# A change to a kernel

A Trainium2 kernel in Tile. Each change is traced through the code before it is run; then its result is given, and at the end why.

## The inputs

From the reference program:

~~~python
D_MODEL = 1024
BATCH = 1
SEQ = 256
DEPTH = 2
CHUNK = 64
N_MIXERS = 2
D_FF = 2816
S5_WIDTH = D_MODEL
S5_GROUP_CH = 16
S5_GROUPS = S5_WIDTH // S5_GROUP_CH
S5_STATE = 64
DT_MIN = 0.001
DT_MAX = 0.1
GMLP_BLOCK = 128
GMLP_WIDTH = D_MODEL
GMLP_HEADS = 8
GMLP_HEAD_CH = GMLP_WIDTH // GMLP_HEADS
DN_ALPHA = (2.0 * DEPTH) ** 0.25
DN_BETA = (8.0 * DEPTH) ** -0.25
LN_EPS = 1e-5
N_S5_LAYERS = (DEPTH + 1) // 2
N_GMLP_LAYERS = DEPTH // 2
kernel_name = "hybrid_s5_gmlp_macaron_deepnorm"
~~~

The reference program's inputs, by name, type and shape:

~~~text
x: float32 [1, 256, 1024]
ln_g: float32 [2, 3, 1024]
ln_b: float32 [2, 3, 1024]
ffn_w_in: float32 [2, 2, 1024, 5632]
ffn_w_out: float32 [2, 2, 2816, 1024]
s5_w_in: float32 [1, 1024, 1024]
s5_a_re: float32 [1, 64, 64]
s5_a_im: float32 [1, 64, 64]
s5_log_dt: float32 [1, 64]
s5_b_re: float32 [1, 64, 64, 16]
s5_b_im: float32 [1, 64, 64, 16]
s5_c_re: float32 [1, 64, 16, 64]
s5_c_im: float32 [1, 64, 16, 64]
s5_d: float32 [1, 1024]
s5_w_glu: float32 [1, 1024, 1024]
s5_b_glu: float32 [1, 1024]
s5_w_out: float32 [1, 1024, 1024]
g_w_in: float32 [1, 1024, 2048]
g_b_in: float32 [1, 2048]
g_ln_g: float32 [1, 1024]
g_ln_b: float32 [1, 1024]
g_w_s: float32 [1, 8, 128, 128]
g_b_s: float32 [1, 8, 128]
g_w_out: float32 [1, 1024, 1024]
~~~

## The kernel

This version passes the check below.

~~~python
import math
from contextlib import ExitStack
import concourse.bass as bass
import concourse.tile as tile
from concourse import mybir
from concourse.masks import make_identity
from concourse._compat import with_exitstack
F32 = mybir.dt.float32
F32R = mybir.dt.float32r
I32 = mybir.dt.int32
AF = mybir.ActivationFunctionType
ALU = mybir.AluOpType
PSUM = bass.MemoryType.PSUM
P = 128
D = 1024
KD = D // P
SEQ = 256
DFF = 2816
FC = 256
NCH = DFF // FC
ALPHA = math.sqrt(2.0)
EPS = 1e-5
HEADS = 8
PAIRS = 32
CT = 8
T = 4
NS = SEQ // T
TWO_PI = (6.28125, 0.0019350051879882812, 3.019916050561733e-07)
LN2 = (0.693359375, -2.12194440e-4)
ROUND = 1.5 * 2.0 ** 23
SUB = 2048
SUBS = (("ffn", 0, 0), ("s5", 0, 1), ("ffn", 0, 2), ("ffn", 1, 0), ("gmlp", 1, 1), ("ffn", 1, 2))
N_SPLIT = 5
N_RAW = 3
N_Q = 6
N_SMALL = 18
class Stream:
    def __init__(self, nc, raw_pool, split_pool):
        self.nc, self.raw_pool, self.split_pool = nc, raw_pool, split_pool
        self.specs, self.raws, self.parts = [], {}, {}
        self.n_loaded = self.n_split = self.n_done = 0
        self.background = []
        self.limit = None
    def add(self, *parts):
        self.specs.append(parts)
        return len(self.specs) - 1
    def load(self):
        i = self.n_loaded
        raw = self.raw_pool.tile([P, SUB], F32, tag="raw", name=f"raw{i}")
        for dst, src in self.specs[i]:
            self.nc.sync.dma_start(out=dst(raw), in_=src)
        self.raws[i] = raw
        self.n_loaded += 1
    def next_block(self):
        i = self.n_split
        if i == self.n_loaded:
            self.load()
        raw = self.raws.pop(i)
        hi = self.split_pool.tile([P, SUB], F32R, tag="hi", name=f"hi{i}")
        lo = self.split_pool.tile([P, SUB], F32R, tag="lo", name=f"lo{i}")
        self.parts[i] = (hi, lo)
        self.n_split += 1
        return raw, hi, lo
    def split(self, pieces=1, eng=None):
        nc = self.nc
        eng = eng or [nc.vector]
        raw, hi, lo = self.next_block()
        w = SUB // pieces
        for p in range(pieces):
            s = slice(p * w, (p + 1) * w)
            nc.scalar.copy(hi[:, s], raw[:, s])
            eng[p % len(eng)].tensor_tensor(lo[:, s], raw[:, s], hi[:, s].bitcast(F32), op=ALU.subtract)
    def split_slowly(self):
        nc = self.nc
        raw, hi, lo = self.next_block()
        nc.scalar.copy(hi, raw)
        def rest(s):
            nc.vector.tensor_tensor(lo[:, s], raw[:, s], hi[:, s].bitcast(F32), op=ALU.subtract)
        return [lambda s=slice(p, p + SUB // 2): rest(s) for p in (0, SUB // 2)]
    def fill(self):
        end = len(self.specs) if self.limit is None else self.limit
        while self.n_loaded < end and self.n_loaded - self.n_split < N_RAW:
            self.load()
    def tick(self, n=1, pieces=1, eng=None):
        while n and self.n_split < len(self.specs) and self.n_split - self.n_done < N_SPLIT:
            self.split(pieces, eng)
            self.fill()
            n -= 1
        if self.background:
            self.background.pop(0)()
    def get(self, i):
        while self.n_split <= i:
            assert self.n_split - self.n_done < N_SPLIT
            self.tick()
        return self.parts[i]
    def done(self, i):
        self.parts.pop(i)
        self.n_done += 1
@with_exitstack
def hybrid(ctx: ExitStack, tc: tile.TileContext, a: dict, out: bass.AP, subs=SUBS):
    nc = tc.nc
    pool = lambda name, bufs, **kw: ctx.enter_context(tc.tile_pool(name=name, bufs=bufs, **kw))
    const = pool("const", 1)
    raw_p = pool("raw", N_RAW)
    split_p = pool("split", N_SPLIT)
    xt_p = pool("xt", 1)
    g_p = pool("g", 2)
    gt_p = pool("gt", 7)
    ln_p = pool("ln", 1)
    st_p = pool("st", 2)
    mm_p = pool("mm", 4, space=PSUM)
    acc_p = pool("acc", 4, space=PSUM)
    ident = const.tile([P, P], F32, name="ident")
    make_identity(nc, ident)
    zero = const.tile([P, P], F32R, name="zero")
    nc.gpsimd.memset(zero.bitcast(F32), 0.0)
    mhalf = const.tile([P, 1], F32, name="mhalf")
    nc.gpsimd.memset(mhalf, -0.5)
    h = [const.tile([P, D], F32, name=f"h{t}") for t in range(2)]
    xt = xt_p.tile([P, 2, 2, KD, P], F32R, name="xt")
    xth, xtl = ([xt[:, t, j] for t in range(2)] for j in range(2))
    ws = Stream(nc, raw_p, split_p)
    def transpose_split(src, hi, lo, n, perm=False):
        ps = mm_p.tile([P, 512], F32, tag="mm", name="tps")
        for j in range(n):
            nc.tensor.transpose(ps[:, j * P:(j + 1) * P], src[:, j * P:(j + 1) * P], ident)
        v = ps[:, :n * P].rearrange("p (n t) -> p n t", n=n)
        if perm:
            v = v.rearrange("p n (k t) -> p n t k", t=T)
            hi, lo = (x.rearrange("p n (t k) -> p n t k", t=T) for x in (hi, lo))
        nc.scalar.copy(hi, v)
        nc.vector.tensor_tensor(lo, v, hi.bitcast(F32), op=ALU.subtract)
    def make_xt(t, perm=False):
        for g in range(2):
            s = slice(4 * g, 4 * g + 4)
            transpose_split(h[t][:, 512 * g:512 * g + 512], xth[t][:, s], xtl[t][:, s], 4, perm)
    def mm3(ps, xh, xl, wh, wl, start, stop):
        nc.tensor.matmul(ps, xh, wh, start=start, stop=False)
        nc.tensor.matmul(ps, xh, wl, start=False, stop=False)
        nc.tensor.matmul(ps, xl, wh, start=False, stop=stop)
    def mm3t(ps, wh, wl, k, start, stop):
        xh, xl = (xt[:, :, j, k] for j in range(2))
        nc.tensor.matmul(ps, wh, xh, start=start, stop=False)
        nc.tensor.matmul(ps, wh, xl, start=False, stop=False)
        nc.tensor.matmul(ps, wl, xh, start=False, stop=stop)
    def load_ln(li, si, eng):
        g = ln_p.tile([P, D], F32, tag="gam", name="gam")
        b = ln_p.tile([P, D], F32, tag="bet", name="bet")
        eng.dma_start(out=g, in_=a["ln_g"][li, si:si + 1, :].broadcast_to([P, D]))
        eng.dma_start(out=b, in_=a["ln_b"][li, si:si + 1, :].broadcast_to([P, D]))
        return g, b
    def rstd_of(mv, eps):
        rstd = st_p.tile([P, 2], F32, tag="rstd", name="rstd")
        nc.gpsimd.tensor_scalar(rstd[:, 0:1], mv[:, 1:2], eps, 1.0, op0=ALU.add, op1=ALU.mult)
        nc.gpsimd.tensor_tensor(rstd[:, 1:2], rstd[:, 0:1], mhalf, op=ALU.pow)
        return rstd[:, 1:2]
    def normalize(dst, src, mv, rstd, g, b):
        for n in range(2):
            s = slice(512 * n, 512 * n + 512)
            nc.vector.scalar_tensor_tensor(src[:, s], in0=src[:, s], scalar=mv[:, 0:1], in1=g[:, s], op0=ALU.subtract, op1=ALU.mult)
        for n in range(2):
            s = slice(512 * n, 512 * n + 512)
            nc.vector.scalar_tensor_tensor(dst[:, s], in0=src[:, s], scalar=rstd, in1=b[:, s], op0=ALU.mult, op1=ALU.add)
    def layernorm(t, acc, gb, hscale, eps):
        r = ln_p.tile([P, D], F32, tag="r", name="r", bufs=2)
        st = st_p.tile([P, 2, 6], F32, tag="bst", name="bst")
        for n in range(2):
            s = slice(512 * n, 512 * n + 512)
            nc.vector.scalar_tensor_tensor(r[:, s], in0=h[t][:, s], scalar=hscale, in1=acc[n], op0=ALU.mult, op1=ALU.add)
            nc.vector.bn_stats(st[:, n], r[:, s])
        mv = st_p.tile([P, 2], F32, tag="mv", name="mv")
        nc.vector.bn_aggr(mv, st)
        normalize(h[t], r, mv, rstd_of(mv, eps), *gb)
    def add_cols(w, col, width):
        ids = []
        for kh in range(2):
            src = w[512 * kh:512 * kh + 512, col:col + width].rearrange("(k p) n -> p k n", p=P)
            ids.append(ws.add((lambda raw: raw.rearrange("p (k n) -> p k n", k=4), src)))
        return ids
    def add_rows(w, row):
        src = w[row:row + 256, :].rearrange("(k p) n -> p k n", p=P)
        return ws.add((lambda raw: raw.rearrange("p (k n) -> p k n", k=2), src))
    def in_mm(ids, t, ps, ks):
        for k in ks:
            wh, wl = ws.get(ids[k // 4])
            s = slice(512 * (k % 4), 512 * (k % 4) + 512)
            mm3(ps, xth[t][:, k], xtl[t][:, k], wh[:, s], wl[:, s], k == 0, k == KD - 1)
    def done(ids):
        for i in ids:
            ws.done(i)
    def new_acc():
        return [acc_p.tile([P, 512], F32, tag="acc", name="acc") for _ in range(2)]
    def close(li, si, acc, blocks, mm, hscale, eps, first, last):
        gb = load_ln(li, si, nc.sync if first else nc.gpsimd)
        for t in range(2):
            for j, b in enumerate(blocks):
                for n, kt in [(0, 0), (0, 1), (1, 0), (1, 1)]:
                    mm(j, t, n, kt, acc[t][n])
                if t == 1:
                    ws.done(b)
                    if j == 0:
                        ws.tick(1, 2, [nc.gpsimd, nc.vector])
                elif j < len(blocks) - 1:
                    ws.tick()
            if t == 1 and not last:
                make_xt(0, next_kind[li, si] == "s5")
                ws.tick(1, 2, [nc.gpsimd, nc.vector])
            layernorm(t, acc[t], gb, hscale, eps)
            if last:
                for n in range(2):
                    s = slice(512 * n, 512 * n + 512)
                    (nc.sync, nc.scalar)[n].dma_start(out=out[0, P * t:P * t + P, s], in_=h[t][:, s])
    def plan_ffn(li, fi, fine):
        w_in, w_out = a["ffn_w_in"][li, fi], a["ffn_w_out"][li, fi]
        ids = {"in": {}, "out": {}}
        def add_in(c):
            ids["in"][c] = []
            for kh in range(2):
                parts = []
                step = 2 if fine and c == 0 else 4
                for k in range(0, 4, step):
                    for g in range(2):
                        col = g * DFF + c * FC
                        row = 512 * kh + P * k
                        src = w_in[row:row + P * step, col:col + FC].rearrange("(k p) n -> p k n", p=P)
                        dst = lambda raw, g=g, k=k, step=step: raw.rearrange("p (k g n) -> p k g n", k=4, g=2)[:, k:k + step, g, :]
                        parts.append((dst, src))
                ids["in"][c].append(ws.add(*parts))
        add_in(0)
        add_in(1)
        for c in range(2, NCH):
            add_in(c)
            ids["out"][c - 2] = add_rows(w_out, (c - 2) * FC)
        for c in (NCH - 2, NCH - 1):
            ids["out"][c] = add_rows(w_out, c * FC)
        return ids
    def ffn(ids, li, si, first, last):
        acc = [None, None]
        gts = {}
        pend = []
        def new_gt(c, m):
            if (c, m) not in gts:
                gts[c, m] = gt_p.tile([P, 2, SEQ], F32R, tag="gt", name="gt")
            return gts[c, m]
        def finish_g():
            while pend:
                c, t, g = pend.pop(0)
                ps = mm_p.tile([P, 2, P], F32, tag="mm", name="tps")
                for m in range(2):
                    nc.tensor.transpose(ps[:, m], g[:, m * P:(m + 1) * P], ident)
                for m in range(2):
                    hi, lo = (new_gt(c, m)[:, j, P * t:P * t + P] for j in range(2))
                    nc.scalar.copy(hi, ps[:, m])
                    nc.vector.tensor_tensor(lo, ps[:, m], hi.bitcast(F32), op=ALU.subtract)
        def in_act(c, t, ps):
            sgg = g_p.tile([P, 2, FC], F32, tag="sgg", name="sgg")
            sg, g = sgg[:, 0], sgg[:, 1]
            nc.scalar.activation(sg, ps[:, :FC], AF.Silu)
            nc.vector.tensor_tensor(g, ps[:, FC:], sg, op=ALU.mult)
            pend.append((c, t, g))
        def step_in(c, t):
            ps = mm_p.tile([P, 512], F32, tag="mm", name="ips")
            in_mm(ids["in"][c], t, ps, range(4))
            if t:
                finish_g()
            ws.tick()
            in_mm(ids["in"][c], t, ps, range(4, KD))
            in_act(c, t, ps)
            if t == 1:
                done(ids["in"][c])
            ws.tick()
        def chunk_in(c):
            for m in range(2):
                ps = mm_p.tile([P, 2, SEQ], F32, tag="mm", name="ips")
                for g in range(2):
                    for k in range(KD):
                        wh, wl = ws.get(ids["in"][c][k // 4])
                        s = slice(512 * (k % 4) + FC * g + P * m, 512 * (k % 4) + FC * g + P * m + P)
                        mm3t(ps[:, g], wh[:, s], wl[:, s], k, k == 0, k == KD - 1)
                    if (m, g) == (1, 1):
                        done(ids["in"][c])
                    if g:
                        act_t(c, m, ps)
                    if (m, g) == (0, 1):
                        finish_g()
                    ws.tick()
        def act_t(c, m, ps):
            sgg = g_p.tile([P, 2, SEQ], F32, tag="sgg", name="sgg")
            sg, g = sgg[:, 0], sgg[:, 1]
            x = new_gt(c, m)
            nc.scalar.activation(sg, ps[:, 0], AF.Silu)
            nc.vector.tensor_tensor(g, ps[:, 1], sg, op=ALU.mult)
            nc.scalar.copy(x[:, 0], g)
            nc.vector.tensor_tensor(x[:, 1], g, x[:, 0].bitcast(F32), op=ALU.subtract)
        def start_in():
            i = ids["in"][0]
            ps = [mm_p.tile([P, 512], F32, tag="mm", name="ips") for _ in range(2)]
            make_xt(0)
            ws.tick(1, 4)
            in_mm(i, 0, ps[0], range(4))
            make_xt(1)
            ws.tick(1, 4)
            in_mm(i, 1, ps[1], range(4))
            in_mm(i, 0, ps[0], range(4, KD))
            in_mm(i, 1, ps[1], range(4, KD))
            ws.tick(2)
            for t in range(2):
                in_act(0, t, ps[t])
            done(i)
        def mm_out(c, t, n, kt, ps):
            gh, gl = (gts[c, kt][:, j, P * t:P * t + P] for j in range(2))
            wh, wl = ws.get(ids["out"][c])
            s = slice(D * kt + 512 * n, D * kt + 512 * n + 512)
            mm3(ps, gh, gl, wh[:, s], wl[:, s], c == 0 and kt == 0, c == NCH - 1 and kt == 1)
        def step_out(c, t):
            if c == 0:
                acc[t] = new_acc()
            for kt in range(2):
                for n in range(2):
                    mm_out(c, t, n, kt, acc[t][n])
            if t == 1:
                ws.done(ids["out"][c])
            ws.tick()
        if first:
            start_in()
            chunk_in(1)
        else:
            step_in(0, 0)
            step_in(1, 0)
            make_xt(1)
            step_in(0, 1)
            step_in(1, 1)
        for c in range(2, NCH):
            chunk_in(c)
            if c < NCH - 1:
                step_out(c - 2, 0)
                step_out(c - 2, 1)
        c0 = NCH - 3
        close(li, si, acc, [ids["out"][c] for c in range(c0, NCH)], lambda j, t, n, kt, ps: mm_out(c0 + j, t, n, kt, ps),
              2 * ALPHA, 4 * EPS, first, last)
    def close_mixer(ids, li, si, operand, hscale, eps, first, last):
        def mm(j, t, n, kt, ps):
            wh, wl = ws.get(ids[j])
            k = 2 * j + kt
            s = slice(D * kt + 512 * n, D * kt + 512 * n + 512)
            mm3(ps, *operand(k, t), wh[:, s], wl[:, s], k == 0, k == KD - 1)
        acc = [new_acc(), new_acc()]
        for t in range(2):
            for n, kt in [(0, 0), (0, 1), (1, 0), (1, 1)]:
                mm(0, t, n, kt, acc[t][n])
        ws.done(ids[0])
        ws.tick()
        close(li, si, acc, ids[1:], lambda j, *args: mm(j + 1, *args), hscale, eps, first, last)
    def plan_gmlp():
        cols = [add_cols(a["g_w_in"][0], c, 512) for c in (1024, 1536, 0, 512)]
        return cols, [add_rows(a["g_w_out"][0], 256 * b) for b in range(4)]
    def load_gmlp(pool):
        row = lambda ap: ap.broadcast_to([P, ap.shape[-1]])
        b_v = pool.tile([P, D], F32, name="b_v")
        nc.gpsimd.dma_start(out=b_v, in_=row(a["g_b_in"][0:1, D:2 * D]))
        vg = pool.tile([P, D], F32, name="vg")
        nc.gpsimd.dma_start(out=vg, in_=row(a["g_ln_g"][0:1, :]))
        vb = pool.tile([P, D], F32, name="vb")
        nc.gpsimd.dma_start(out=vb, in_=row(a["g_ln_b"][0:1, :]))
        b_u = load_column(pool, a["g_b_in"][0, 0:D], "b_u")
        b_s = pool.tile([P, HEADS, P], F32, name="b_s")
        nc.gpsimd.dma_start(out=b_s.rearrange("p h i -> p (h i)"), in_=row(a["g_b_s"].rearrange("o h i -> o (h i)")))
        w_s = pool.tile([P, HEADS, P], F32, name="w_s")
        nc.gpsimd.dma_start(out=w_s, in_=a["g_w_s"][0].rearrange("h i j -> i h j"))
        w_st = pool.tile([P, HEADS, P], F32, name="w_st")
        return b_v, vg, vb, b_u, b_s, w_s, w_st
    def prepare_gmlp(par):
        w_s, w_st = par[5:]
        for q in range(2):
            ps = mm_p.tile([P, 512], F32, tag="mm", name="wps")
            for j in range(4):
                nc.tensor.transpose(ps[:, j * P:(j + 1) * P], w_s[:, 4 * q + j], ident)
            nc.scalar.copy(w_st[:, 4 * q:4 * q + 4], ps.rearrange("p (h i) -> p h i", h=4))
        nc.gpsimd.memset(w_st[64:128, :, 0:64], 0.0)
    def gmlp(plan, par, pool, li, si, first, last):
        cols, rows = plan
        b_v, vg, vb, b_u, b_s, _, w_st = par
        v = [pool.tile([P, D], F32, name=f"v{t}") for t in range(2)]
        u = [pool.tile([P, SEQ], F32, name=f"u{h}") for h in range(HEADS)]
        def step_v(c, t):
            ps = mm_p.tile([P, 512], F32, tag="mm", name="zps")
            in_mm(cols[c], t, ps, range(4))
            ws.tick()
            in_mm(cols[c], t, ps, range(4, KD))
            if t == 1:
                done(cols[c])
            ws.tick()
            return c, t, ps
        def act_v(c, t, ps):
            z = v[t][:, 512 * c:512 * c + 512]
            nc.vector.tensor_tensor(z, ps, b_v[:, 512 * c:512 * c + 512], op=ALU.add)
            nc.scalar.activation(z, z, AF.Gelu_apprx_tanh)
        def step_u(hd):
            ids = cols[2 + hd // 4]
            ps = mm_p.tile([P, SEQ], F32, tag="mm", name="zps")
            for k in range(KD):
                wh, wl = ws.get(ids[k // 4])
                s = slice(512 * (k % 4) + P * (hd % 4), 512 * (k % 4) + P * (hd % 4) + P)
                mm3t(ps, wh[:, s], wl[:, s], k, k == 0, k == KD - 1)
            nc.scalar.activation(u[hd], ps, AF.Gelu_apprx_tanh, bias=b_u[:, hd:hd + 1])
            if hd % 4 == 3:
                done(ids)
            ws.tick()
        def norm_v(t):
            st = st_p.tile([P, 2, 6], F32, tag="bst", name="bst")
            for n in range(2):
                nc.vector.bn_stats(st[:, n], v[t][:, 512 * n:512 * n + 512])
            mv = st_p.tile([P, 2], F32, tag="mv", name="mv")
            nc.vector.bn_aggr(mv, st)
            normalize(v[t], v[t], mv, rstd_of(mv, EPS), vg, vb)
        def spatial(hd):
            ps = mm_p.tile([P, 2, 2, P], F32, tag="mm", name="sps")
            for j in range(2):
                for t in range(2):
                    nc.tensor.matmul(ps[:, j, t], v[t][:, (hd + j) * P:(hd + j + 1) * P], w_st[:, hd + j], start=True, stop=True)
            for j in range(2):
                us = u[hd + j].rearrange("p (t i) -> p t i", t=2)
                x = g_p.tile([P, 2, P], F32, tag="sgg", name="x")
                nc.vector.tensor_tensor(x, ps[:, j], b_s[:, hd + j].unsqueeze(1).broadcast_to([P, 2, P]), op=ALU.add)
                nc.vector.tensor_tensor(us, us, x, op=ALU.mult)
        gated = []
        def split_g(hd):
            x = (gt_p if hd < 7 else g_p).tile([P, 2, SEQ], F32R, tag="gt" if hd < 7 else "sgg", name="gated")
            nc.scalar.copy(x[:, 0], u[hd])
            nc.vector.tensor_tensor(x[:, 1], u[hd], x[:, 0].bitcast(F32), op=ALU.subtract)
            gated.append(x)
        pend = [step_v(0, 0), step_v(1, 0)]
        make_xt(1)
        for x in pend:
            act_v(*x)
        norm_v(0)
        for c in range(2):
            act_v(*step_v(c, 1))
        norm_v(1)
        for hd in range(HEADS):
            step_u(hd)
            if hd >= 4:
                spatial(2 * hd - 8)
                for x in range(2):
                    split_g(2 * hd - 8 + x)
        close_mixer(rows, li, si, lambda k, t: [gated[k][:, j, P * t:P * t + P] for j in range(2)], ALPHA, EPS, first, last)
    def load_column(pool, src, name):
        t = pool.tile([P, CT], F32, name=name)
        with nc.allow_non_contiguous_dma(reason="1024 values, transposed"):
            nc.sync.dma_start(out=t, in_=src.rearrange("(j p) -> p j", p=P))
        return t
    def plan_s5():
        cols = [add_cols(a["s5_w_in"][0], c, 512) for c in (0, 512)]
        glu = [add_rows(a["s5_w_glu"][0], 256 * b) for b in range(4)]
        return cols, glu, [add_rows(a["s5_w_out"][0], 256 * b) for b in range(4)]
    def prepare_s5(sm, qp, dram):
        V, G = nc.vector, nc.gpsimd
        MUL, ADD, SUB = ALU.mult, ALU.add, ALU.subtract
        small = lambda name: sm.tile([P, PAIRS], F32, tag="sm", name=name, bufs=N_SMALL)
        big = lambda name, shape: qp.tile(shape, F32, tag="q", name=name)
        over = lambda x, n: x.unsqueeze(len(x.shape)).broadcast_to([*x.shape, n])
        def tt(e, o, x, y, op):
            e.tensor_tensor(o, x, y, op=op)
            return o
        def ts(e, o, x, s1, op0, s2, op1):
            e.tensor_scalar(o, x, s1, s2, op0=op0, op1=op1)
            return o
        load = nc.sync.dma_start
        m4 = sm.tile([P, PAIRS], F32, name="m4")
        val, zs = {}, []
        res = {"m4": m4, "rows": dram.tile([CT, P, 2, 4, P], F32, name="rows"), "tc": dram.tile([CT, P, D], F32, name="tc")}
        def loads():
            val["raw"] = sm.tile([PAIRS, 2, P], F32, tag="s5t", name="s5a")
            for j, nm in enumerate(("s5_a_re", "s5_a_im")):
                load(out=val["raw"][:, j], in_=a[nm][0].rearrange("(q g) p -> q (g p)", g=2))
            val["ldt"] = small("ldt")
            with nc.allow_non_contiguous_dma(reason="64 values"):
                for g in range(2):
                    src = a["s5_log_dt"].rearrange("o (q g) -> g o q", g=2)[g]
                    load(out=val["ldt"][64 * g:64 * g + 64, :], in_=src.broadcast_to([64, PAIRS]))
            res["d"] = load_column(sm, a["s5_d"][0], "s5d")
            res["bg"] = load_column(sm, a["s5_b_glu"][0], "s5bg")
        def exp(x, name):
            k, r, o = small("ek"), small("er"), small(name)
            e = [small("ee") for _ in range(2)]
            ts(G, x, x, -170.0, ALU.max, 170.0, ALU.min)
            ts(G, k, x, 1.0 / math.log(2.0), MUL, ROUND, ADD)
            ts(G, k, k, -ROUND, ADD, 1.0, MUL)
            ts(G, r, k, -LN2[0], MUL, 0.0, ADD)
            tt(G, r, x, r, ADD)
            ts(G, o, k, -LN2[1], MUL, 0.0, ADD)
            tt(G, r, r, o, ADD)
            ts(G, o, r, 1.0 / 5040.0, MUL, 1.0 / 720.0, ADD)
            for n in (120.0, 24.0, 6.0, 2.0, 1.0, 1.0):
                tt(G, o, o, r, MUL)
                ts(G, o, o, 1.0 / n, ADD, 1.0, MUL)
            ts(G, r, k, -126.0, ALU.max, 127.0, ALU.min)
            tt(G, k, k, r, SUB)
            for j, part in enumerate((r, k)):
                ts(G, e[j], part, 127.0, ADD, ROUND, ADD)
            val[name], val["e"] = o, e
        def exp_end(name):
            for e in val["e"]:
                V.tensor_scalar(e.bitcast(I32), e.bitcast(I32), 23, None, op0=ALU.logical_shift_left)
                tt(G, val[name], val[name], e, MUL)
        def turn_a():
            ps = mm_p.tile([P, 512], F32, tag="mm", name="aps")
            for j in range(2):
                nc.tensor.transpose(ps[:, PAIRS * j:PAIRS * j + PAIRS], val["raw"][:, j], ident[:PAIRS, :PAIRS])
            for j, nm in enumerate(("ar", "ai")):
                val[nm] = small(nm)
                nc.scalar.copy(val[nm], ps[:, PAIRS * j:PAIRS * j + PAIRS])
            exp(val["ldt"], "dt")
        def angle():
            exp_end("dt")
            th, n, x = tt(G, small("th"), val["ai"], val["dt"], MUL), small("n"), small("x")
            ts(G, n, th, 1.0 / (2.0 * math.pi), MUL, ROUND, ADD)
            ts(G, n, n, -ROUND, ADD, 1.0, MUL)
            for part in TWO_PI:
                ts(G, x, n, -part, MUL, 0.0, ADD)
                tt(G, th, th, x, ADD)
            ts(G, th, th, 3.1415925, ALU.min, -3.1415925, ALU.max)
            val["th"] = th
        def magnitude():
            exp(tt(G, small("adr"), val["ar"], val["dt"], MUL), "mag")
        def sines():
            cs, sn = small("cs"), small("sn")
            nc.scalar.activation(cs, val["th"], AF.Sin, scale=0.5)
            nc.scalar.activation(sn, val["th"], AF.Sin)
            val["cs"], val["sn"] = cs, sn
            exp_end("mag")
        def lambdas():
            cs, sn, mag, ar, ai = (val[x] for x in ("cs", "sn", "mag", "ar", "ai"))
            tt(G, cs, cs, cs, MUL)
            ts(G, cs, cs, -2.0, MUL, 1.0, ADD)
            lr, li, den, t1 = small("lr"), small("li"), small("den"), small("t1")
            tt(G, m4, mag, mag, MUL)
            tt(G, m4, m4, m4, MUL)
            tt(G, lr, mag, cs, MUL)
            tt(G, li, mag, sn, MUL)
            tt(G, den, ar, ar, MUL)
            tt(G, t1, ai, ai, MUL)
            tt(G, den, den, t1, ADD)
            val.update(lr=lr, li=li, den=den)
        def coefs():
            lr, li, den, ar, ai = (val[x] for x in ("lr", "li", "den", "ar", "ai"))
            V.reciprocal(den, den)
            lm, t1, t2 = small("lm"), small("t1"), small("t2")
            val["fac"] = big("fac", [P, 2 * T, 2, PAIRS])
            cf = [val["fac"][:, t] for t in range(T)]
            cr, ci = (cf[T - 1][:, j] for j in range(2))
            ts(G, lm, lr, -1.0, ADD, 1.0, MUL)
            tt(G, t1, lm, ar, MUL)
            tt(G, t2, li, ai, MUL)
            tt(G, cr, t1, t2, ADD)
            tt(G, t1, li, ar, MUL)
            tt(G, t2, lm, ai, MUL)
            tt(G, ci, t1, t2, SUB)
            tt(G, cr, cr, den, MUL)
            tt(G, ci, ci, den, MUL)
            for t in reversed(range(T - 1)):
                (cr, ci), (lcr, lci) = ((cf[x][:, 0], cf[x][:, 1]) for x in (t + 1, t))
                tt(G, t1, lr, cr, MUL)
                tt(G, t2, li, ci, MUL)
                tt(G, lcr, t1, t2, SUB)
                tt(G, t1, lr, ci, MUL)
                tt(G, t2, li, cr, MUL)
                tt(G, lci, t1, t2, ADD)
            G.tensor_scalar(res["bg"], res["bg"], 0.5, 0.0, op0=MUL, op1=ADD)
            val["cf"] = cf
        def spread():
            cq = val["fac"][:, T:].rearrange("p a b c -> p (a b c)").rearrange("p (r j s) -> p r j s", r=2, s=4)
            for t in range(T):
                for sq in range(4):
                    G.tensor_copy(cq[32 * t:32 * t + 32, :, :, sq], val["cf"][t][32 * sq:32 * sq + 32])
            val["cq"] = cq
        def seed():
            zc, zn = zs[-1] if zs else (val["cs"], val["sn"])
            oc, os, t1, t2 = small("zc"), small("zs"), small("zt"), small("zu")
            tt(G, t1, zn, zn, MUL)
            tt(G, t2, zc, zc, MUL)
            tt(G, oc, t2, t1, SUB)
            tt(G, os, zc, zn, MUL)
            ts(G, os, os, 2.0, MUL, 0.0, ADD)
            tt(G, t1, oc, oc, MUL)
            tt(G, t2, os, os, MUL)
            tt(G, t1, t1, t2, ADD)
            ts(G, t1, t1, -0.5, MUL, 1.5, ADD)
            tt(G, oc, oc, t1, MUL)
            tt(G, os, os, t1, MUL)
            zs.append((oc, os))
        def grow(x, level, z):
            L = 1 << level
            zc, zn = (over(v, L) for v in z)
            c, s = (x[:, j, :, 0:L] for j in range(2))
            oc, os = (x[:, j, :, L:2 * L] for j in range(2))
            if "tmp" not in val:
                val["tmp"] = sm.tile([P, 256], F32, tag="s5t", name="s5t")
            t = val["tmp"][:, 0:z[0].shape[1] * L].rearrange("p (q k) -> p q k", k=L)
            tt(G, oc, c, zc, MUL)
            tt(G, t, s, zn, MUL)
            tt(G, oc, oc, t, SUB)
            tt(G, os, c, zn, MUL)
            tt(G, t, s, zc, MUL)
            tt(G, os, os, t, ADD)
        def base_table(level):
            if level == 0:
                val["base"] = ln_p.tile([P, 2, PAIRS, 16], F32, tag="gam", name="base")
                G.memset(val["base"][:, 0, :, 0:1], 1.0)
                G.memset(val["base"][:, 1, :, 0:1], 0.0)
            grow(val["base"], level, zs[level + 1])
        def table(ct, level):
            q = slice(4 * ct, 4 * ct + 4)
            if level == 4:
                val["tb"] = gt_p.tile([P, 2, 4, NS], F32, tag="gt", name="tb")
                for j in range(2):
                    G.tensor_copy(val["tb"][:, j, :, 0:16], val["base"][:, j, q])
            grow(val["tb"], level, [z[:, q] for z in zs[level + 1]])
            if level == 5:
                G.dma_start(out=res["tc"][ct, :, 0:512], in_=val["tb"].rearrange("p j q k -> p (j q k)"))
        def load_b(j):
            nm = ("s5_b_re", "s5_b_im")[j]
            bq = val["bq", j] = qp.tile([P, PAIRS, 4, 16], F32, tag="c", name=f"bq{j}", bufs=2)
            src = a[nm][0].rearrange("(q g) (b p) c -> g b p q c", g=2, b=2)
            for sq in range(4):
                load(out=bq[0:32, :, sq], in_=src[sq // 2, sq % 2])
        def copy_b(j, n):
            nc.scalar.copy(val["bq", j][n:2 * n], val["bq", j][0:n])
        def b_rows(j, part):
            if "s" not in val:
                val["s"] = ln_p.tile([P, 8, 4, 2, 16], F32, tag="bet", name="s")
                V.memset(val["s"], 0.0)
            h = slice(8 * part, 8 * part + 8)
            prod = big("prod", [P, 2, 8, 4, 16])
            for i in range(2):
                tt(V, prod[:, i], val["bq", i][:, h], over(val["cq"][:, i ^ j, h], 16), MUL)
            for g in range(2):
                x = slice(2 * g, 2 * g + 2)
                tt(V, val["s"][:, :, x, g], prod[:, 0, :, x], prod[:, 1, :, x], (SUB, ADD)[j])
        def b_turn(j, part):
            w = big("w", [P, 8, P])
            V.transpose(w.rearrange("p j s -> p (j s)"), val["s"].rearrange("p j s g c -> p (j s g c)"))
            load(out=res["rows"][2 * part:2 * part + 2, :, j].rearrange("t p q s -> p t q s"),
                 in_=w.rearrange("p (t q) s -> p t q s", t=2))
        def b_load():
            b = val["b"] = big("b", [P, 2, PAIRS, 16])
            for j, nm in enumerate(("s5_b_re", "s5_b_im")):
                load(out=b[:, j], in_=a[nm][0].rearrange("(q g) p c -> (g p) q c", g=2))
            val["bar"] = [ln_p.tile([P, PAIRS, 2, 16], F32, tag="r", name=f"bar{j}", bufs=2) for j in range(2)]
            for x in val["bar"]:
                G.memset(x, 0.0)
        def b_bar(j):
            prod = big("prod", [P, 2, PAIRS, 16])
            for i in range(2):
                tt(V, prod[:, i], val["b"][:, i], over(val["cf"][T - 1][:, i ^ j], 16), MUL)
            for g in range(2):
                s = slice(64 * g, 64 * g + 64)
                tt(V, val["bar"][j][s, :, g], prod[s, 0], prod[s, 1], (SUB, ADD)[j])
        def c_load(j):
            cz = val["cz", j] = big(f"cz{j}", [P, PAIRS, 32])
            V.memset(cz, 0.0)
            src = a[("s5_c_re", "s5_c_im")[j]][0].rearrange("(q g) c (b p) -> g b c q p", g=2, b=2)
            for sq in range(4):
                r = 32 * sq + 16 * (sq // 2)
                load(out=cz[r:r + 16], in_=src[sq // 2, sq % 2])
        def c_turn(j):
            x = qp.tile([P, 2, PAIRS, 32], F32, tag="c", name=f"cm{j}", bufs=2)
            val["c", 0, j], val["c", 1, j] = x[:, 0], x[:, 1]
            res["c", j] = x
            V.transpose(x[:, 0].rearrange("p q c -> p (q c)"), val["cz", j].rearrange("p q c -> p (q c)"))
            if j:
                V.tensor_scalar(x[:, 0], x[:, 0], -1.0, None, op0=MUL)
        def c_lam(d, j, part, e):
            if part == 0:
                if d > 1:
                    val["c", d, j] = big("cl", [P, PAIRS, 32])
                tt(e, val["c", d, j], val["c", d - 1, j], over(val["lr"], 32), MUL)
            elif part == 1:
                val["t4"] = big("t4", [P, PAIRS, 32])
                tt(e, val["t4"], val["c", d - 1, 1 - j], over(val["li"], 32), MUL)
            else:
                tt(e, val["c", d, j], val["c", d, j], val["t4"], (ADD, SUB)[j])
                if d > 1:
                    s = 512 + 256 * (d - 2) + 128 * j
                    nc.gpsimd.dma_start(out=res["tc"][:, :, s:s + 128].rearrange("t p x -> p t x"),
                                        in_=val["c", d, j].rearrange("p (t q) c -> p t (q c)", t=CT))
        def k_products(d):
            if d == 0:
                val["k"] = big("k", [P, CT, 3, 32])
                res["k"] = dram.tile([P, CT * 3 * 32], F32, name="kd")
            n = 2 if d == 0 else 1
            ps = mm_p.tile([P, CT, n, 32], F32, tag="mm", name="kps")
            for ct in range(CT):
                for j in range(2):
                    for q in range(4):
                        rhs = res["c", j][:, :, 4 * ct + q] if d == 0 else val["c", d, j][:, 4 * ct + q].unsqueeze(1)
                        nc.tensor.matmul(ps[32 * q:32 * q + 32, ct], val["bar"][j][:, 4 * ct + q].rearrange("p g c -> p (g c)"),
                                         rhs, start=j == 0, stop=j == 1, tile_position=(0, 32 * q))
            nc.scalar.copy(val["k"][:, :, d:d + n], ps)
            if d:
                nc.gpsimd.dma_start(out=res["k"], in_=val["k"].rearrange("p t d c -> p (t d c)"))
        def call(f, *args):
            return lambda: f(*args)
        none = lambda: None
        work_p = [loads] + [none] * 4 + [turn_a] + [none] * 3 + [angle, magnitude] + [none] * 3 + [sines, lambdas, none, coefs, spread]
        work_p += [seed] * 7 + [call(base_table, l) for l in range(4)]
        work_p += [call(table, ct, l) for ct in range(CT) for l in range(4, 6)]
        work_v = [none] * 2 + [call(load_b, j) for j in range(2)] + [b_load] + [none] * 5 + [call(copy_b, j, n) for j in range(2) for n in (32, 64)]
        work_v += [none] * 6 + [call(b_bar, j) for j in range(2)] + [call(c_load, j) for j in range(2)]
        for part in range(4):
            for j in range(2):
                work_v += [call(b_rows, j, part), call(b_turn, j, part)]
        work_v += [call(c_turn, j) for j in range(2)]
        work_v += [call(c_lam, 1, j, part, V) for j in range(2) for part in range(3)]
        work_p += [none] * (len(work_v) - len(work_p))
        work_p += [call(c_lam, d, j, part, G) for d in (2, 3) for j in range(2) for part in range(3)]
        work_v += [none] * 5 + [call(k_products, 0)] + [none] * 5 + [call(k_products, 2)]
        n = max(len(work_p), len(work_v))
        work_p += [none] * (n - len(work_p))
        work_v += [none] * (n - len(work_v))
        ws.background += [call(lambda x, y: (x(), y()), x, y) for x, y in zip(work_p, work_v)]
        return res
    def s5(plan, res, qp, li, si, first, last):
        cols, glu, rows = plan
        V, G = nc.vector, nc.gpsimd
        MUL, ADD, SUB = ALU.mult, ALU.add, ALU.subtract
        y = [ln_p.tile([P, 4, SEQ], F32, tag="r", name="y", bufs=2) for _ in range(2)]
        uu = [qp.tile([P, 16, 2, NS // 2], F32, tag="q", name="uu") for _ in range(2)]
        w = [qp.tile([P, 2, 4, P], F32, tag="q", name="w") for _ in range(2)]
        tcs = [qp.tile([P, D], F32, tag="q", name="tc") for _ in range(2)] + [ln_p.tile([P, D], F32, tag="gam", name="tc")]
        buf, pend = {}, []
        def buffers():
            buf["yps"] = [mm_p.tile([P, 512], F32, tag="mm", name="yps")[:, 0:SEQ] for _ in range(2)]
        def early_buffers():
            t = [gt_p.tile([P, 2, 4, NS], F32, tag="gt", name="rot") for _ in range(7)]
            buf.update(p=t[0:2], v=t[2], s=t[3], o=t[4:6], h=t[6],
                       pps=[mm_p.tile([P, 2, 4, NS], F32, tag="mm", name="pps") for _ in range(2)])
        def step(c, t, mid=lambda: None):
            ps = acc_p.tile([P, 512], F32, tag="acc", name="ups")
            in_mm(cols[c], t, ps, range(4))
            mid()
            in_mm(cols[c], t, ps, range(4, KD))
            ut = g_p.tile([P, 512], F32, tag="sgg", name="ut")
            nc.scalar.copy(ut, ps)
            V.transpose(uu[c][:, :, t], ps.rearrange("p (q c) -> p q c", c=32))
            pend.append((c, t, ut))
            if t == 1:
                done(cols[c])
        def turn_u():
            c, t, ut = pend.pop(0)
            ps = acc_p.tile([P, 4, P], F32, tag="acc", name="tu")
            for j in range(4):
                nc.tensor.transpose(ps[:, j], ut[:, P * j:P * j + P], ident)
            dst = y[c].rearrange("p j (t h k) -> p j t h k", t=T, h=2)[:, :, :, t]
            nc.scalar.copy(dst, ps.rearrange("p j (t k) -> p j t k", t=T))
        def load_w(ct):
            nc.sync.dma_start(out=w[ct % 2], in_=res["rows"][ct])
        def load_tc(ct):
            nc.sync.dma_start(out=tcs[ct % 3], in_=res["tc"][ct])
        def inject(ct):
            ps = buf["pps"][ct % 2]
            for j in range(2):
                for q in range(4):
                    rhs = uu[ct // 4][:, 4 * (ct % 4) + q].rearrange("p h k -> p (h k)")
                    nc.tensor.matmul(ps[:, j, q], w[ct % 2][:, j, q], rhs, start=True, stop=True)
        def turned(dst, src, ct):
            tab = tcs[ct % 3][:, 0:512].rearrange("p (j q k) -> p j q k", j=2, q=4)
            for j in range(2):
                V.tensor_tensor(dst[j], src, tab[:, j].unsqueeze(1).broadcast_to([P, 2, 4, NS]), op=MUL)
        def sums(dst, src, ops):
            c, s = src
            for j in range(2):
                x, z = (c[:, 0], s[:, 1]) if j == 0 else (c[:, 1], s[:, 0])
                G.tensor_tensor(dst[:, j], x, z, op=ops[j])
        def scan(ct):
            for j in range(2):
                for q in range(4):
                    f = res["m4"][:, 4 * ct + q:4 * ct + q + 1].broadcast_to([P, NS])
                    V.tensor_tensor_scan(buf["s"][:, j, q], f, buf["v"][:, j, q], 0.0, op0=MUL, op1=ADD)
        def read_out(ct):
            x = buf["h"]
            ps = buf["yps"][ct % 2].rearrange("p (t k) -> p t k", t=T)
            u = y[ct // 4][:, ct % 4].rearrange("p (t k) -> p t k", t=T)
            c2 = tcs[ct % 3][:, 512:D].rearrange("p (d j q c) -> p d j q c", d=2, j=2, q=4)
            qs = [slice(32 * q, 32 * q + 32) for q in range(4)]
            for j in range(2):
                for q in range(4):
                    nc.tensor.matmul(ps[qs[q], T - 1], res["c", j][:, 0, 4 * ct + q], x[:, j, q], start=j == 0, stop=j == 1,
                                     tile_position=(0, 32 * q))
            for d in range(T - 1):
                for q in range(4):
                    nc.tensor.matmul(ps[qs[q], d:T - 1], kd[qs[q], ct, d], u[qs[q], 0:T - 1 - d], start=d == 0, stop=False,
                                     tile_position=(32 * q, 32 * q))
            for t in range(T - 1):
                for j in range(2):
                    for q in range(4):
                        c = res["c", j][:, 1, 4 * ct + q] if t == 0 else c2[:, t - 1, j, q]
                        nc.tensor.matmul(ps[qs[q], t, 1:NS], c, x[:, j, q, 0:NS - 1], start=False, stop=t == T - 2 and j == 1,
                                         tile_position=(0, 32 * q))
        def activate(ct):
            yc = y[ct // 4][:, ct % 4]
            V.scalar_tensor_tensor(yc, in0=yc, scalar=res["d"][:, ct:ct + 1], in1=buf["yps"][ct % 2], op0=MUL, op1=ADD)
            nc.scalar.activation(yc, yc, AF.Gelu_apprx_tanh)
            nc.scalar.copy(yx(ct, 0), yc.rearrange("p (t k) -> p t k", t=2))
        def yx(ct, j):
            return xt[:, :, j, ct]
        def split_y(ct):
            yc = y[ct // 4][:, ct % 4]
            G.tensor_tensor(yx(ct, 1), yc.rearrange("p (t k) -> p t k", t=2), yx(ct, 0).bitcast(F32), op=SUB)
        acc = []
        def open_gate():
            for _ in range(4):
                x = acc_p.tile([P, 2, 256], F32, tag="acc", name="gacc")
                nc.tensor.matmul(x.rearrange("p n t -> p (n t)"), zero, zero.unsqueeze(1).broadcast_to([P, 4, P]), start=True, stop=False)
                acc.append(x)
        def gate(ct):
            wh, wl = ws.get(glu[ct // 2])
            yh, yl = (yx(ct, j) for j in range(2))
            for n in range(CT):
                s = slice(D * (ct % 2) + P * n, D * (ct % 2) + P * n + P)
                o = acc[n // 2][:, n % 2]
                nc.tensor.matmul(o, wh[:, s], yh, start=False, stop=False)
                nc.tensor.matmul(o, wh[:, s], yl, start=False, stop=False)
                nc.tensor.matmul(o, wl[:, s], yh, start=False, stop=ct == CT - 1 and n % 2 == 1)
            if ct % 2:
                ws.done(glu[ct // 2])
        def half(n):
            return (buf["p"][0], buf["p"][1], buf["v"], buf["s"])[n // 2][:, n % 2].rearrange("p q k -> p (q k)")
        def tanh(n):
            nc.scalar.activation(half(n), acc[n // 2][:, n % 2], AF.Tanh, bias=res["bg"][:, n:n + 1], scale=0.5)
        def finish(n):
            x = half(n)
            z = buf["o"][n % 2][:, 0].rearrange("p q k -> p (q k)")
            V.scalar_tensor_tensor(z.rearrange("p (k t) -> p t k", t=T), in0=x.rearrange("p (t k) -> p t k", t=T), scalar=1.0,
                                   in1=y[n // 4][:, n % 4].rearrange("p (t k) -> p t k", t=T), op0=ADD, op1=MUL)
            z = z.rearrange("p (t k) -> p t k", t=2)
            nc.scalar.copy(yx(n, 0), z)
            V.tensor_tensor(yx(n, 1), z, yx(n, 0).bitcast(F32), op=SUB)
        ws.limit = glu[-1] + 1
        for ct in range(2):
            load_w(ct)
        for ct in range(2):
            load_tc(ct)
        step(0, 0)
        step(1, 0)
        turn_u()
        make_xt(1, True)
        turn_u()
        step(0, 1)
        def start():
            early_buffers()
            inject(0)
            load_w(2)
            turned(buf["p"], buf["pps"][0], 0)
            sums(buf["v"], buf["p"], (ADD, SUB))
            turn_u()
            scan(0)
            turned(buf["o"], buf["s"], 0)
            sums(buf["h"], buf["o"], (SUB, ADD))
        step(1, 1, start)
        kd = ln_p.tile([P, CT, 3, 32], F32, tag="bet", name="kd")
        nc.sync.dma_start(out=kd.rearrange("p t d c -> p (t d c)"), in_=res["k"])
        load_tc(2)
        later = []
        slow = lambda: later.extend(ws.split_slowly())
        rest = lambda: later.pop(0)() if later else None
        slow()
        buffers()
        for i in range(CT + 2):
            if i + 1 < CT:
                inject(i + 1)
            if i + 3 < CT:
                load_w(i + 3)
            if i == 1:
                turn_u()
                open_gate()
            if 0 < i < CT:
                turned(buf["p"], buf["pps"][i % 2], i)
            rest()
            if 0 <= i - 1 < CT:
                read_out(i - 1)
                if i + 2 < CT:
                    load_tc(i + 2)
            if 0 <= i - 2 < CT:
                gate(i - 2)
            if 0 < i < CT:
                sums(buf["v"], buf["p"], (ADD, SUB))
            if 0 < i < CT:
                scan(i)
                turned(buf["o"], buf["s"], i)
                sums(buf["h"], buf["o"], (SUB, ADD))
            if 0 <= i - 1 < CT:
                activate(i - 1)
                split_y(i - 1)
            rest()
            if i == 1:
                ws.limit = None
            ws.fill()
            if i in (0, 1, 2, 3, 4, 5, 7):
                slow()
        while later:
            rest()
        tanh(0)
        for n in range(CT):
            if n + 1 < CT:
                tanh(n + 1)
            finish(n)
        close_mixer(rows, li, si, lambda k, t: (xth[t][:, k], xtl[t][:, k]), 2 * ALPHA, 4 * EPS, first, last)
    next_kind = {x[1:]: y[0] for x, y in zip(subs, subs[1:])}
    with tc.manual_schedule():
        plans = []
        for n, (kind, li, si) in enumerate(subs):
            if kind == "ffn":
                plans.append(plan_ffn(li, si // 2, n == 0))
            elif kind == "gmlp":
                plans.append(plan_gmlp())
            else:
                plans.append(plan_s5())
        nc.sync.dma_start(out=h[0], in_=a["x"][0, 0:P, :])
        ws.load()
        nc.sync.dma_start(out=h[1], in_=a["x"][0, P:2 * P, :])
        ws.fill()
        kinds = [k for k, _, _ in subs]
        if kinds[0] != "ffn":
            make_xt(0, kinds[0] == "s5")
        stack = None
        for n, (kind, li, si) in enumerate(subs):
            first, last = n == 0, n == len(subs) - 1
            nxt = kinds[n + 1] if kind == "ffn" and not last else kind
            if nxt != "ffn":
                if stack is None:
                    stack = ExitStack()
                    if nxt == "gmlp":
                        gm = stack.enter_context(tc.tile_pool(name="gm", bufs=1))
                        par = load_gmlp(gm)
                        ws.background += [lambda: None] * 12 + [lambda: prepare_gmlp(par)]
                    else:
                        sm = stack.enter_context(tc.tile_pool(name="sm", bufs=1))
                        qp = stack.enter_context(tc.tile_pool(name="qp", bufs=N_Q))
                        dr = stack.enter_context(tc.tile_pool(name="dr", bufs=1, space=bass.MemoryType.DRAM))
                        res = prepare_s5(sm, qp, dr)
            if kind == "s5" or kind == "gmlp":
                print("left", len(ws.background))
                while ws.background:
                    ws.background.pop(0)()
            if kind == "ffn":
                ffn(plans[n], li, si, first, last)
            elif kind == "gmlp":
                gmlp(plans[n], par, gm, li, si, first, last)
            else:
                s5(plans[n], res, qp, li, si, first, last)
            if kind != "ffn":
                stack.close()
                stack = None
_INS = ["x", "ln_g", "ln_b", "ffn_w_in", "ffn_w_out", "s5_w_in", "s5_a_re", "s5_a_im", "s5_log_dt", "s5_b_re", "s5_b_im",
        "s5_c_re", "s5_c_im", "s5_d", "s5_w_glu", "s5_b_glu", "s5_w_out", "g_w_in", "g_b_in", "g_ln_g", "g_ln_b",
        "g_w_s", "g_b_s", "g_w_out"]
def kernel(**inputs):
    import numpy as _np
    import concourse.bacc as _bacc
    from concourse.bass_utils import run_bass_kernel_spmd as _run
    nc = _bacc.Bacc("TRN2", target_bir_lowering=False, num_devices=1)
    arrays, aps = {}, {}
    for name in _INS:
        v = _np.ascontiguousarray(inputs[name])
        arrays[f"in_{name}"] = v
        aps[name] = nc.dram_tensor(f"in_{name}", v.shape, mybir.dt.from_np(v.dtype), kind="ExternalInput").ap()
    out = nc.dram_tensor("out_0", (1, SEQ, D), F32, kind="ExternalOutput").ap()
    with tile.TileContext(nc) as tc:
        hybrid(tc, aps, out)
    r = _run(nc, [arrays], core_ids=[0])
    return r.results[0]["out_0"]
~~~

## The check

Each version is built for the chip and then run in the instruction-level simulator with its race detector on. The run must end, and the outputs must be finite and agree with the reference within bounds. A version can fail by a data race, a semaphore race, a deadlock, NaN or inf, wrong values, a read of memory that it has not written, or a refusal by the build. The simulator fills memory that was never written with NaN and refuses most reads of bytes that still belong to an earlier tile. Tile gives a tile its slot at its first write; tiles of one tag take their slots in the order in which the code first writes them, while other ready work may be reordered; a deadlock over slots is found when the kernel is built.

## Change 1, to the kernel above

~~~diff
--- before.py
+++ after.py
@@ -618,14 +618,15 @@
             grow(val["tb"], level, [z[:, q] for z in zs[level + 1]])
             if level == 5:
                 G.dma_start(out=res["tc"][ct, :, 0:512], in_=val["tb"].rearrange("p j q k -> p (j q k)"))
-        def load_b(j):
+        def load_b(j, half):
             nm = ("s5_b_re", "s5_b_im")[j]
-            bq = val["bq", j] = qp.tile([P, PAIRS, 4, 16], F32, tag="c", name=f"bq{j}", bufs=2)
+            bq = val["bq", j, half] = big(f"bq{j}", [P, 16, 4, 16])
             src = a[nm][0].rearrange("(q g) (b p) c -> g b p q c", g=2, b=2)
             for sq in range(4):
-                load(out=bq[0:32, :, sq], in_=src[sq // 2, sq % 2])
-        def copy_b(j, n):
-            nc.scalar.copy(val["bq", j][n:2 * n], val["bq", j][0:n])
+                load(out=bq[0:32, :, sq], in_=src[sq // 2, sq % 2][:, 16 * half:16 * half + 16])
+        def copy_b(j, half, n):
+            bq = val["bq", j, half]
+            nc.scalar.copy(bq[n:2 * n], bq[0:n])
         def b_rows(j, part):
             if "s" not in val:
                 val["s"] = ln_p.tile([P, 8, 4, 2, 16], F32, tag="bet", name="s")
@@ -633,7 +634,8 @@
             h = slice(8 * part, 8 * part + 8)
             prod = big("prod", [P, 2, 8, 4, 16])
             for i in range(2):
-                tt(V, prod[:, i], val["bq", i][:, h], over(val["cq"][:, i ^ j, h], 16), MUL)
+                bq = val["bq", i, part // 2][:, 8 * (part % 2):8 * (part % 2) + 8]
+                tt(V, prod[:, i], bq, over(val["cq"][:, i ^ j, h], 16), MUL)
             for g in range(2):
                 x = slice(2 * g, 2 * g + 2)
                 tt(V, val["s"][:, :, x, g], prod[:, 0, :, x], prod[:, 1, :, x], (SUB, ADD)[j])
@@ -705,16 +707,26 @@
         work_p = [loads] + [none] * 4 + [turn_a] + [none] * 3 + [angle, magnitude] + [none] * 3 + [sines, lambdas, none, coefs, spread]
         work_p += [seed] * 7 + [call(base_table, l) for l in range(4)]
         work_p += [call(table, ct, l) for ct in range(CT) for l in range(4, 6)]
-        work_v = [none] * 2 + [call(load_b, j) for j in range(2)] + [b_load] + [none] * 5 + [call(copy_b, j, n) for j in range(2) for n in (32, 64)]
-        work_v += [none] * 6 + [call(b_bar, j) for j in range(2)] + [call(c_load, j) for j in range(2)]
-        for part in range(4):
-            for j in range(2):
-                work_v += [call(b_rows, j, part), call(b_turn, j, part)]
-        work_v += [call(c_turn, j) for j in range(2)]
-        work_v += [call(c_lam, 1, j, part, V) for j in range(2) for part in range(3)]
-        work_p += [none] * (len(work_v) - len(work_p))
-        work_p += [call(c_lam, d, j, part, G) for d in (2, 3) for j in range(2) for part in range(3)]
-        work_v += [none] * 5 + [call(k_products, 0)] + [none] * 5 + [call(k_products, 2)]
+        work_p += [none] * 4 + [call(c_lam, d, j, part, G) for d in (2, 3) for j in range(2) for part in range(3)]
+        work_v = {}
+        def place(at, step, *items):
+            for i, x in enumerate(items):
+                work_v.setdefault(at + i * step, []).append(x)
+        copies = lambda half: [call(copy_b, j, half, n) for j in range(2) for n in (32, 64)]
+        rows = lambda part: [call(f, j, part) for j in range(2) for f in (b_rows, b_turn)]
+        place(2, 1, *[call(c_load, j) for j in range(2)])
+        place(4, 1, b_load, *[call(load_b, j, 0) for j in range(2)])
+        place(9, 1, *[call(c_turn, j) for j in range(2)])
+        place(11, 1, *copies(0))
+        place(18, 1, *[call(c_lam, 1, j, part, V) for j in range(2) for part in range(3)])
+        place(24, 1, call(b_bar, 0), call(b_bar, 1))
+        place(27, 1, *rows(0), *rows(1))
+        place(34, 1, call(k_products, 0))
+        place(33, 2, *[call(load_b, j, 1) for j in range(2)])
+        place(38, 1, *copies(1))
+        place(41, 1, *rows(2), *rows(3))
+        place(61, 1, call(k_products, 2))
+        work_v = [(lambda fs: lambda: [f() for f in fs])(work_v.get(i, [])) for i in range(max(work_v) + 1)]
         n = max(len(work_p), len(work_v))
         work_p += [none] * (n - len(work_p))
         work_v += [none] * (n - len(work_v))
~~~

### Trace

1. The hunks.
- `load_b(j, half)`: `bq` moves from tag "c" (bufs=2, [P,32,4,16]) to `big`, tag "q" (`N_Q = 6` slots), shape [P,16,4,16] fp32 = 4096 B. The source is cut to 16 pairs.
- `copy_b(j, half, n)`: the same partition copies on `val["bq", j, half]`.
- `b_rows`: reads `val["bq", i, part // 2][:, 8*(part%2):+8]`.
- Schedule: `c_lam` d=2,3 follows four `none` in `work_p`; `work_v` is built by `place`. This changes the order of tiles in tags "q" and "c" and the PSUM tag "mm".

2. Indices in `work_p`: `loads` 0, `turn_a` 5, `angle` 9, `magnitude` 10, `sines` 14, `lambdas` 15, `coefs` 17, `spread` 18, `seed` 19-25, `base_table` 26-29, `table` 30-45, `none` 46-49, `c_lam` d=2 at 50-55, d=3 at 56-61. Within a step `(x(), y())` runs the `work_p` item first.

3. Indices in `work_v`: `c_load` 2, 3; `b_load` 4; `load_b(j,0)` 5, 6; `c_turn` 9, 10; `copies(0)` 11-14; `c_lam` d=1 at 18-23; `b_bar` 24, 25; `rows(0)` 27-30; `rows(1)` 31-34; `k_products(0)` 34; `load_b(0,1)` 33, `load_b(1,1)` 35; `copies(1)` 38-41; `rows(2)` 41-44; `rows(3)` 45-48; `k_products(2)` 61. In a shared step the order is that of the `place` calls: 33 is `b_rows(1,1)` then `load_b(0,1)`; 34 is `b_turn(1,1)` then `k_products(0)`; 41 is `copy_b(1,1,64)` then `b_rows(0,2)`.

4. Is each name written before its first read?
- `c_turn(j)` (9, 10) reads `cz` from 2, 3.
- `c_lam(1,...)` at 18 reads `lr`, `li` from `lambdas` at 15 and `val["c",0,j]` from 9, 10.
- `b_bar` (24) reads `b` (4) and `cf[T-1]` (17).
- `b_rows(0,0)` at 27 reads `cq` (18) and both half-0 tiles, filled on partitions 0:32 by DMA, 32:64 and 64:128 by the copies ending at 14.
- `b_rows(0,2)` at 41 reads both half-1 tiles; the last copy comes just before it in the same step.
- `k_products(0)` at 34 reads `bar` (24, 25) and `res["c", j]` with both halves done by 23.
- `k_products(2)` at 61 reads `val["c",2,j]`, finished at 52 and 55.
All are in order.

5. Indexing. `src[sq//2, sq%2]` is [p=32, q=32, c=16]; the slice gives [32,16,16], matching `bq[0:32, :, sq]`. Part 3 maps to half 1, columns 8:16, pairs 24..31, equal to `h = slice(24, 32)` on `cq`. The values are those of the old layout.

6. Tag "c": without `bq`, only `cm0`, `cm1` ([P,2,32,32], 8192 B) use its two slots, taken at 9 and 10. Two tiles, two slots, no wait. Space: tag "q" already holds 4096 B tiles, so no growth.

7. Tag "q", six slots, as (first write, last access):
cz0 (2,9), cz1 (3,10), b (4,25), bq00 (5,33), bq10 (6,33), fac (17,47), t4 (19,20), t4 (22,23), prod (24), prod (25), prod (27), w (28), prod (29), w (30), prod (31), w (32), prod (33), bq01 (33,47), w (34), k (34,61), bq11 (35,47), prod/w at 41-48, then cl and t4.

8. Occupancy, first trips. After 6: five live. After 10: b, bq00, bq10. At 17 fac makes four; t4 makes five at 19-20 and 22-23; prod makes five at 24 and 25, then b goes. From 27 to 32: bq00, bq10, fac plus one prod or w, with two spare slots.

9. Middle trips. At 33 prod takes a fourth slot; `tt(V, prod[:, i], bq, ...)` are the last reads of bq00 and bq10. bq01 is the fifth, w at 34 the sixth at worst. k at 34 can take the slot of any earlier prod, w or half-0 tile, all with last accesses earlier in the code. After 35: fac, bq01, k, bq11. Steps 41-48 add prod or w: five, six while a `w` DMA to `res["rows"]` is still reading. Each wait is on an access issued earlier in the code, so no cycle forms.

10. Last trips. After 48 only k is live. cl20 (50; last read by `c_lam(3,1,1)` at 60), t4 (51,52), cl21 (53; last read by `k_products(2)` at 61, as is cl20), t4 (54,55), cl30 (56,58), t4 (57,58): k, cl20, cl21, cl30, t4 = five. cl31 (59,61), t4 (60,61): five, six if cl30's DMA is pending. Correction to the note above: cl20's last read is at 61, which leaves the counts unchanged.

11. Does the result rest on slots coming from a free pool? With strict rotation of six, prod at 24 (ninth tile) would wait on b (third), last read at 25 on the same VectorE queue: a cycle. The passing code decides this. Its order is b, fac, prod, prod, cz0, cz1, prod, w, ...: w of `b_turn(0,0)` is the eighth tile and would wait on fac, the second, read by later `b_rows` on VectorE. That code builds, so slots are taken from whichever is free, and the counts of steps 8-10 apply.

12. Tags shared with the first FFN. Ticks in that FFN: `start_in` 3, `chunk_in(1)` 4, c=2..9 six each = 48, c=10 four: 59 ticks (items 0-58), before any extra tick from `get`. `close` then calls `load_ln`, which needs "gam" and "bet" (one slot each), and `layernorm` needs "r" (two slots).
- "bet": `s` is written at 27 and last read by `b_turn(1,3)` at 48, before 59.
- "gam": `base` is last read at table step 44.
- "r": `bar0/1` are last read by `k_products(2)` at 61. In `close`, t=0 ticks for j=0 and j=1, items 59 and 60, then `layernorm(0)` allocates `r` with both slots held by `bar`. Item 61 would come at the t=1, j=0 tick, after `layernorm(0)` in the code.

13. Does that close a cycle, and do the counts hold? Old length: `work_v` was 2+2+1+5+4+6+2+2+16+2+6 = 48, then `k_products(0)` at 53, `k_products(2)` at 59, which ran at the first tick of `close`, before `layernorm(0)`. The move to 61 passes that point unless `get` adds ticks. Block order: in0 = 0,1; in1 = 2,3; in2 = 4,5; out0 = 6; and so on. `start_in` splits 0, 1, then 2, 3 (`tick(2)`); `done` gives n_done=2. `chunk_in(1)` ticks split 4, 5, 6, then 7 after `done` (n_done=4), and 8 at the last tick is not reached: four ticks give 4, 5, 6 at the first three (7-2=5 caps), 7 at the fourth. Each chunk round uses three blocks and offers six ticks, so splits stay ahead and `get` never ticks. The count of 59 stands.

14. The cycle. `layernorm(0)` writes `r` on VectorE: `scalar_tensor_tensor(r[:, s], ...)`, waiting for a `bar` release, which needs the `k_products(2)` matmuls. Under `tc.manual_schedule()` these sit on TensorE after the t=1, j=0 matmuls, which need nothing from `r`. But step 61 first runs `c_lam(3,1,2)` on GpSimd, behind `rstd_of`, which waits on `bn_aggr`; of the cl tiles the matmuls read cl20 and cl21 only, finished at 55. Their `ps` from "mm" is free, and the t=1, j=0 weights were split by item 60's tick or earlier, ahead of `layernorm(0)`. In program order TensorE can reach them without `r`. The `bar` release depends on those matmuls alone, so `r` waits, then proceeds. How the builder treats a slot freed by a later-traced instruction under `manual_schedule` is not printed.

15. Weighing. Data flow, shapes and tag "q" close. The riskiest access is `r` in `layernorm(0)` waiting on `bar`, read by `k_products(2)` later in the code. No true engine cycle appears, since those matmuls need only `val["c", 2, j]` and `bar`. A pass is forecast, with a slot deadlock at build as the main risk if allocation follows code order strictly.

Verdict before the run: it passes the check (chance of passing: 57 in 100).

### Result

The version passed the check.

## Why change 1 passed

A near version deadlocked:

~~~text
DeadlockException: Deadlock detected!
Tile prod_2233 (needed by I-2234, InstTensorTensor from kernel.py::463) is waiting for a slot of tag 'q' of pool 'qp' (bufs=6); all of that tag's slots are held by bq0_1400, bq1_1901, cl_2123, cl_2231, fac_858, k_1442.
Tile raw34_2254 (needed by I-2255, InstDMACopy from kernel.py::51) is waiting for a slot of tag 'raw' of pool 'raw' (bufs=3); all of that tag's slots are held by raw31_2070, raw32_2091, raw33_2229.
If the tiles on a line above must be live at the same time, raise bufs= for their tag or give some of them another tag.
  line 982, in kernel: with tile.TileContext(nc) as tc:
~~~

From that version to this one:

~~~diff
--- before.py
+++ after.py
@@ -708,5 +708,5 @@
         work_p += [seed] * 7 + [call(base_table, l) for l in range(4)]
         work_p += [call(table, ct, l) for ct in range(CT) for l in range(4, 6)]
-        work_p += [none] * 3 + [call(c_lam, d, j, part, G) for d in (2, 3) for j in range(2) for part in range(3)]
+        work_p += [none] * 4 + [call(c_lam, d, j, part, G) for d in (2, 3) for j in range(2) for part in range(3)]
         work_v = {}
         def place(at, step, *items):
@@ -721,10 +721,9 @@
         place(18, 1, *[call(c_lam, 1, j, part, V) for j in range(2) for part in range(3)])
         place(24, 1, call(b_bar, 0), call(b_bar, 1))
-        place(27, 2, *rows(0), *rows(1))
-        place(31, 1, call(k_products, 0))
-        place(30, 1, call(load_b, 0, 1))
-        place(42, 1, call(load_b, 1, 1))
-        place(43, 1, *copies(1))
-        place(46, 1, *rows(2), *rows(3))
+        place(27, 1, *rows(0), *rows(1))
+        place(34, 1, call(k_products, 0))
+        place(33, 2, *[call(load_b, j, 1) for j in range(2)])
+        place(38, 1, *copies(1))
+        place(41, 1, *rows(2), *rows(3))
         place(61, 1, call(k_products, 2))
         work_v = [(lambda fs: lambda: [f() for f in fs])(work_v.get(i, [])) for i in range(max(work_v) + 1)]
~~~

The tight place is tag "q", with `N_Q = 6` slots, now also holding the `bq` halves. The rule comes from the message: a tile waits at its first write for a free slot of its tag, and the build deadlocks if no holder can be released.

In the near version `place(46, 1, *rows(2), *rows(3))` put `b_rows(1, 3)` at step 52, while `[none] * 3` started `c_lam` d=2 at 49. At 52 the second `cl` is written first, so both half-1 `bq`, `fac`, `k` and two `cl` are live, the six holders named. `prod_2233` is that step's `prod`, the only `prod` that the code writes after the second `cl`. The `bq` tiles and `fac` wait for that same `b_rows`. The `cl` tiles and `k` wait for `k_products(2)`, which needs the second `cl` finished through a `t4` that also needs a "q" slot. The `raw34_2254` wait likely follows from the stalled VectorE queue, which carries the splits.

Here `place(41, 1, *rows(2), *rows(3))` ends the reads of `bq` and `fac` at 47 and the last `w` at 48. `[none] * 4` puts the first `cl` at 50. From 50 on, at most `k`, `t4` and four `cl` are held. Either hunk alone is not run. The pass settles nothing about the chip.

The trace in hindsight. The forecast was right. Steps 9 and 10 decided it: the occupancy count of tag "q", with `bq` and `fac` finished before the first `cl` at 50, is the margin that the near version lacked. Step 10 first gave cl20's last read as 60 and corrected it to 61, the read by `k_products(2)`.

Step 14 rested on builder behaviour that is not printed: `r` in `layernorm(0)` waits for a `bar` slot freed by the later-traced `k_products(2)`. The result settles that this builds and runs in the simulator. Step 11 inferred a free pool of slots from the passing code, and the pass agrees. Step 15 ranked tag "r" as the riskiest place, while the near version's deadlock lay in tag "q".

To carry over. When a change moves tiles into a shared tag or re-times two interleaved work lists, list each tile's first write and last access by step and count the live tiles against `bufs`. At each full step, check that some holder is released without needing the waiting tile, another slot of that tag, or, under `tc.manual_schedule()`, work written after the waiting write on its engine.
